# A change to a kernel

A Trainium2 kernel in raw Bass. Each change is traced through the code before it is run; then its result is given, and at the end why.

## The inputs

From the reference program:

~~~python
D_MODEL = 1024
BATCH = 1
SEQ = 512
DEPTH = 2
N_EVEN = (DEPTH + 1) // 2
N_ODD = DEPTH // 2
EPS = 1e-6
NEG_INF = -1e30
A_GROUPS = 4
A_GROUP_DIM = 128
A_CHUNK = 128
A_WIDTH = A_GROUPS * A_GROUP_DIM
B_HEADS = 8
B_KV_HEADS = 2
B_HEAD_DIM = 64
B_WIDTH = B_HEADS * B_HEAD_DIM
B_KV_WIDTH = B_KV_HEADS * B_HEAD_DIM
CMP_BLOCK = 32
CMP_STRIDE = 16
CMP_HIDDEN = 128
SLC_BLOCK = 64
SLC_TOPK = 16
WINDOW = 512
Q_BLOCK = 128
N_BRANCH = 3
MIX_WIDTH = A_WIDTH + B_WIDTH
EVEN_IN = 2 * A_WIDTH + B_WIDTH + 6 * B_KV_WIDTH + N_BRANCH * B_HEADS
EVEN_SPLITS = [int(c) for c in np.cumsum([A_WIDTH, A_WIDTH, B_WIDTH] + [B_KV_WIDTH] * 6)]
C_HEADS = 8
C_HEAD_DIM = 128
C_WIDTH = C_HEADS * C_HEAD_DIM
C_CHUNK = 64
ODD_IN = 4 * C_WIDTH
P_HEADS = 8
P_QDIM = 256
P_NKEYS = 128
P_TOPK = 16
P_EXPERTS = P_NKEYS * P_NKEYS
P_TOK_BLOCK = 128
kernel_name = "hybrid_gmlp_nsa_hgrn2_peer"
_drawn_inputs = setup_inputs
def setup_inputs(seed: int = 0) -> dict:
    key = jax.random.key(seed)
    ks = jax.random.split(key, 24)
    nrm = lambda k, shape, sc: jax.random.normal(k, shape, jnp.float32) * sc
    gain = lambda k, shape: 1.0 + 0.02 * jax.random.normal(k, shape, jnp.float32)
    return {
        "x": nrm(ks[0], (BATCH, SEQ, D_MODEL), 1.0),
        "norm_mix": gain(ks[1], (DEPTH, D_MODEL)),
        "norm_ffn": gain(ks[2], (DEPTH, D_MODEL)),
        "final_norm": gain(ks[3], (D_MODEL,)),
        "even_w_in": nrm(ks[4], (N_EVEN, D_MODEL, EVEN_IN), D_MODEL ** -0.5),
        "gmlp_ln_w": gain(ks[5], (N_EVEN, A_WIDTH)),
        "gmlp_w_s": nrm(ks[6], (N_EVEN, A_GROUPS, A_CHUNK, A_CHUNK), A_CHUNK ** -0.5),
        "gmlp_b_s": gain(ks[7], (N_EVEN, A_GROUPS, A_CHUNK)),
        "nsa_cmp_pos": nrm(ks[8], (N_EVEN, CMP_BLOCK, B_HEAD_DIM), 0.1),
        "nsa_ck_w1": nrm(ks[9], (N_EVEN, CMP_BLOCK * B_HEAD_DIM, CMP_HIDDEN), (CMP_BLOCK * B_HEAD_DIM) ** -0.5),
        "nsa_ck_w2": nrm(ks[10], (N_EVEN, CMP_HIDDEN, B_HEAD_DIM), CMP_HIDDEN ** -0.5),
        "nsa_cv_w1": nrm(ks[11], (N_EVEN, CMP_BLOCK * B_HEAD_DIM, CMP_HIDDEN), (CMP_BLOCK * B_HEAD_DIM) ** -0.5),
        "nsa_cv_w2": nrm(ks[12], (N_EVEN, CMP_HIDDEN, B_HEAD_DIM), CMP_HIDDEN ** -0.5),
        "even_w_out": nrm(ks[13], (N_EVEN, MIX_WIDTH, D_MODEL), MIX_WIDTH ** -0.5),
        "odd_w_in": nrm(ks[14], (N_ODD, D_MODEL, ODD_IN), D_MODEL ** -0.5),
        "hgrn_lower_bounds": nrm(ks[15], (DEPTH, C_WIDTH), 0.1),
        "hgrn_norm_w": gain(ks[16], (N_ODD, C_WIDTH)),
        "odd_w_out": nrm(ks[17], (N_ODD, C_WIDTH, D_MODEL), C_WIDTH ** -0.5),
        "peer_w_q": nrm(ks[18], (DEPTH, D_MODEL, P_HEADS * P_QDIM), D_MODEL ** -0.5),
        "peer_keys": nrm(ks[19], (DEPTH, P_HEADS, 2, P_NKEYS, P_QDIM // 2), (P_QDIM // 2) ** -0.5),
        "peer_u": nrm(ks[20], (DEPTH, P_EXPERTS, D_MODEL), D_MODEL ** -0.5),
        "peer_v": nrm(ks[21], (DEPTH, P_EXPERTS, D_MODEL), P_HEADS ** -0.5),
    }
def setup_inputs(seed=0):
    import zlib
    import numpy as np
    out = dict(_drawn_inputs(seed))
    spreads = {}
    factors = {'final_norm': 3.001, 'gmlp_ln_w': 2.728, 'hgrn_lower_bounds': 4.699, 'hgrn_norm_w': 3.397}
    for name, (base, spread) in spreads.items():
        noise = np.random.default_rng([zlib.crc32(name.encode()), seed]).standard_normal(out[name].shape)
        drawn = base * np.exp(spread * noise) if base else spread * noise
        out[name] = __import__('jax').numpy.asarray(drawn.astype(out[name].dtype))
    for name, factor in factors.items():
        out[name] = (out[name] * factor).astype(out[name].dtype)
    return out
~~~

## The kernel

This version passes the check below. Parts that the changes do not touch are left out, as marked.

~~~python
import concourse.bass as bass
from concourse import mybir
from contextlib import ExitStack
D_MODEL = 1024
SEQ = 512
DEPTH = 2
P = 128
TB = SEQ // P
KC = D_MODEL // P
EPS = 1e-6
NEG = -1e30
A_GROUPS = 4
B_HEADS = 8
HD = 64
CMP_BLOCK = 32
CMP_STRIDE = 16
N_CMP = (SEQ - CMP_BLOCK) // CMP_STRIDE + 1
# ... lines 18 to 20 left out
C_HEADS = 8
LEVELS = 7
P_HEADS = 8
TOPK = 16
NKEYS = 128
ROW = 2 * D_MODEL
NBUF = 8
GRP = 4
class Event:
    def __init__(self, sem, prime=2):
        self.sem, self.prime = sem, prime
# ... lines 32 to 35 left out
        self.eng, self.sem, self.n = eng, sem, 0
# ... lines 37 to 43 left out
def build(nc, x, wcol_mix, w_ffn, w_fin, w_even, ln_w, ws_t, b_s, pos, ck1, ck2, cv1, cv2, w_out_e,
# ... lines 45 to 50 left out
    AXX = mybir.AxisListType.X
    ds = bass.ds
    with ExitStack() as ctx:
        def sb(name, shape, dt=fp32):
            return ctx.enter_context(nc.sbuf_tensor(name, shape, dt))
# ... lines 56 to 58 left out
        def event(name, prime=2):
            e = Event(sem(name), prime)
            events.append(e)
            return e
        RA = sb("region_a", [P, KC * W_EVEN])
        RG = sb("region_g", [P, NBUF * ROW])
        RH = sb("region_h", [P, KC * SEQ])
        RC = sb("region_c", [P, 5632])
        X = sb("x_res", [P, TB + 1, D_MODEL])
        ident_z = sb("ident_z", [P, 2 * P])
        ident = ident_z[:, 0:P]
# ... lines 70 to 77 left out
        PS = ctx.enter_context(nc.psum_tensor("ps", [P, 8, 512], fp32))
        def carve(region, at, *shape):
            n = 1
            for s in shape:
                n *= s
            v = region[:, at:at + n]
            if len(shape) == 2:
                v = v.rearrange("p (a b) -> p a b", a=shape[0])
            if len(shape) == 3:
                v = v.rearrange("p (a b c) -> p a b c", a=shape[0], b=shape[1])
            return v
# ... lines 89 to 99 left out
        hT = carve(RH, 0, KC, SEQ)
        We = carve(RA, 0, KC, W_EVEN)
        tg = taker(RG)
        w_out_sb = tg(KC, D_MODEL)
# ... lines 104 to 106 left out
        vcd = tg(2, SEQ)
        tc = taker(RC)
        xnS = tc(2, D_MODEL)
        kT = tc(2, SEQ)
        vsw = tc(TB, 2, P)
        gates = tc(TB, 24)
        gu = tc(SEQ)
        gv = tc(SEQ)
        kvc = X[:, TB, :].rearrange("p (a b) -> p a b", a=2)
        alibi_c = tc(TB, N_CMP)
        valid_c = tc(TB, N_CMP)
        bs_sb = sb("bs_sb", [P, A_GROUPS])
        mean = sb("mean", [P, 4])
        w2s = sb("w2s", [P, 2, HD])
        pos_sb = sb("pos_sb", [P, CMP_BLOCK // 2])
        posb = sb("posb", [P, 2])
        hid = sb("hid", [P, 2, 2 * N_CMP])
        kcmp = sb("kcmp", [P, N_CMP])
# ... lines 125 to 144 stand in the diff
        wo_odd = carve(RG, 0, KC, D_MODEL)
        og = taker(RG, 8192 + KC * SEQ)
        qs, kk, bb, fg, gs, iS, sigm, ob = (og(SEQ) for _ in range(8))
        oc2 = taker(RC)
        dE = oc2(2, SEQ)
        qE = oc2(2, SEQ)
        kE = oc2(2, SEQ)
        attn = oc2(SEQ)
        kdT = oc2(SEQ)
        qd = oc2(SEQ)
        kd = oc2(SEQ)
        eb = oc2(SEQ)
        Sst = sb("state", [P, TB - 1, P])
        hgw = X[:, TB, :]
        lb = sb("lb", [P, 2, 8])
        lbst = sb("lbst", [P, 2, 2])
        lbraw = sb("lbraw", [P, 2, 8])
        wq = carve(RA, 0, KC, 2 * D_MODEL)
# ... lines 163 to 199 left out
        x_in, we_in, small_in, w1_in, wout_in = (sem(n) for n in ("x_in", "we_in", "small_in", "w1_in", "wout_in"))
        dup_in = sem("dup_in")
        wq_in, ffn_in, lb_in = sem("wq_in"), sem("ffn_in"), sem("lb_in")
        slab_in = [sem("slab_in0"), sem("slab_in1")]
        fin_in, stored = sem("fin_in"), [sem("stored0"), sem("stored1")]
        ss_ready, rs_ready = event("ss_ready"), event("rs_ready")
        xn_ready, xT_done, hT_ready = event("xn_ready"), event("xT_done"), event("hT_ready")
        fm_done, fm_out = event("fm_done"), event("fm_out")
        tm_done, uv_out, vsw_out = event("tm_done"), event("uv_out"), event("vsw_out")
        ln_ss, ln_rs, ln_done = event("ln_ss"), event("ln_rs"), event("ln_done")
        mix_done, a_ready, aT_done, aT_out = event("mix_done"), event("a_ready"), event("aT_done"), event("aT_out")
        posb_done, posb_out, hid_done, hid_out, cmp_done, cmp_out = (
            event(n) for n in ("posb_done", "posb_out", "hid_done", "hid_out", "cmp_done", "cmp_out"))
        q_staged, gate_sig = event("q_staged"), event("gate_sig")
        sc_done, z_ready, ec_ready, pc_ready, p_ready, pT_done, pT_out, pv_done, o_ready = (
# ... lines 215 to 220 stand in the diff
            event(n) for n in ("sig_ready", "fg_ready", "lf_ready", "dd_ready", "e_ready", "qe_ready",
                               "ke_ready", "lv_out"))
        lv_done = event("lv_done", 4)
        og_final = event("og_final")
        i_out, kds_ready, ebe_ready, kd_ready, kdT_done, kdT_out, kv_done, s_ready, oi_done, osq_ready = (
            event(n) for n in ("i_out", "kds_ready", "ebe_ready", "kd_ready", "kdT_done", "kdT_out", "kv_done",
                               "s_ready", "oi_done", "osq_ready"))
        oss_ready, ors_ready, og_ready, ogT_done, ogT_out = (
            event(n) for n in ("oss_ready", "ors_ready", "og_ready", "ogT_done", "ogT_out"))
        qk_ready = event("qk_ready")
        pxn_ready, pxT_done, pxT_out = event("pxn_ready"), event("pxT_done"), event("pxT_out")
        rq_done, rq_out, rqT_done, rqT_out, rs_done, rs_out = (
            event(n) for n in ("rq_done", "rq_out", "rqT_done", "rqT_out", "rs_done", "rs_out"))
        routed, gexp_in, gexp_out = event("routed"), event("gexp_in"), event("gexp_out")
        dots_ready, gelu_ready, w_ready, diag_ready = (
            event(n) for n in ("dots_ready", "gelu_ready", "w_ready", "diag_ready"))
        slot_done = event("slot_done", NBUF)
# ... lines 238 to 240 left out
        def after(eng, ev, n):
            v = ev.at(n)
            if isinstance(v, int):
                eng.wait_ge(ev.sem, v)
            else:
                r = eng.to_reg(v)
                eng.wait_ge(primed, 1)
                eng.wait_ge(ev.sem, r)
        def reached(eng, s, v):
            if isinstance(v, int):
                eng.wait_ge(s, v)
            else:
                r = eng.to_reg(v)
                eng.wait_ge(primed, 1)
                eng.wait_ge(s, r)
        def bc(ap, n):
            shape = list(ap.shape)
            return ap.unsqueeze(len(shape)).broadcast_to(shape + [n])
# ... lines 259 to 262 left out
        UNITS = 8
        def unit(i):
            return i // 2, i % 2
        LAYER_SLOTS = TB * P_HEADS * TOPK
        LAYER_UNITS = TB * P_HEADS
        @block.sync
        def _(sp):
            for e in events:
                sp.sem_inc(e.sem, e.prime)
            sp.sem_inc(primed, 1)
            sp.dma_start(X[:, 0:TB, :], x.rearrange("(b p) d -> p b d", p=P)).then_inc(x_in, 16)
# ... lines 274 to 276 left out
            sp.dma_start(ws_sb, ws_t).then_inc(small_in, 16)
            sp.dma_start(pos_sb[:], pos).then_inc(small_in, 16)
            sp.dma_start(w2s[:, 0, :], ck2).then_inc(small_in, 16)
            sp.dma_start(w2s[:, 1, :], cv2).then_inc(small_in, 16)
# ... lines 281 to 287 stand in the diff
                    src = kvc[g * HD:(g + 1) * HD, kv, :]
# ... lines 289 to 296 stand in the diff
            sp.dma_start(wrow, w_ffn[0:1, :].partition_broadcast(P)).then_inc(ffn_in, 16)
            after(sp, acc_out, TB - 1)
            sp.dma_start(hgw, hg_w.partition_broadcast(P)).then_inc(lb_in, 16)
            sp.dma_start(slab[:, 0, :], w_odd[0]).then_inc(slab_in[0], 16)
            sp.dma_start(slab[:, 1, :], w_odd[1]).then_inc(slab_in[1], 16)
            sp.dma_start(wq, w_q[1]).then_inc(wq_in, 16)
            sp.dma_start(keysT, keys[1]).then_inc(wq_in, 16)
            with sp.Fori(0, C_HEADS // 2 - 1) as hp:
                for e in range(2):
                    after(sp, pr_done, hp * 2 + e)
                    sp.dma_start(slab[:, e, :], w_odd[ds(hp * 2 + (e + 2), 1)].rearrange("o p n -> (o p) n")
                                 ).then_inc(slab_in[e], 16)
            after(sp, pr_done, C_HEADS - 1)
            sp.dma_start(wo_odd, w_out_o).then_inc(wout_in, 16)
# ... lines 311 to 320 left out
        def _(pool):
# ... lines 322 to 328 left out
            pool.sem_inc(half_set, 1)
# ... lines 330 to 359 left out
            pool.sem_inc(consts, 1)
# ... lines 361 to 365 left out
            pool.sem_inc(rs_ready.sem, 1)
            for tb in range(TB):
                after(pool, ln_ss, tb)
                inverse_root(mean[:], rstd[:, 4:8], 4, P)
                pool.sem_inc(ln_rs.sem, 1)
            def peer(layer):
                after(pool, ss_ready, 1 + 2 * layer)
                inverse_root(stat[:, 0:TB], rstd[:, 0:TB], TB, D_MODEL)
                pool.sem_inc(rs_ready.sem, 1)
# ... lines 375 to 388 left out
            pool.sem_inc(rs_ready.sem, 1)
            link.reset()
            with pool.Fori(0, C_HEADS) as h:
                for lev in range(LEVELS):
# ... lines 393 to 397 left out
                    k_ = kk.rearrange(left, h=2, l=n)[:, :, 0, :]
                    e_ = dE[:, lev % 2, :].rearrange(left, h=2, l=n)[:, :, 0, :]
                    g.tensor_tensor(o_, k_, e_, ALU.mult).then_inc(ke_ready.sem, 1)
                after(pool, oss_ready, h)
                inverse_root(mean[:], rstd[:, 4:8], 4, P)
                pool.sem_inc(ors_ready.sem, 1)
# ... lines 404 to 407 left out
            pool.sem_inc(rs_ready.sem, 1)
        @block.scalar
        def _(act):
# ... lines 411 to 414 left out
            for ch in range(8):
                after(act, fm_done, ch)
                dst = qT[:, ch, :] if ch < 4 else (kvc[:, ch - 4, :] if ch < 6 else kT[:, ch - 6, :])
                a.activation(dst, PS[:, 6 + ch % 2, :], ACT.Copy).then_inc(fm_out.sem, 1)
            for tb in range(TB):
# ... lines 420 to 425 left out
                a.activation(gates[:, tb, :], PS[:, 3 * (tb % 2) + 2, 256:280], ACT.Copy).then_inc(vsw_out.sem, 1)
                after(act, aT_done, tb)
                a.activation(mixT[:, 0:4, tb * P:(tb + 1) * P], v3(PS[:, 7, :], 4), ACT.Copy).then_inc(aT_out.sem, 1)
            after(act, vsw_out, TB - 1)
            link(a.activation(gates.rearrange("p a b -> p (a b)"), gates.rearrange("p a b -> p (a b)"), ACT.Sigmoid))
            act.sem_inc(gate_sig.sem, 1)
            after(act, posb_done, 0)
            link(a.activation(posb[:], PS[:, 0, 0:2], ACT.Copy))
            after(act, hid_done, 0)
            for kv in range(2):
                i = a.activation(hid[:, kv, :], PS[:, 1, kv * 64:kv * 64 + 2 * N_CMP], ACT.Gelu_apprx_tanh,
                                 bias=posb[:, kv:kv + 1])
            i.then_inc(hid_out.sem, 1)
            after(act, cmp_done, 0)
            a.activation(kcmp[:], PS[:, 2, 0:N_CMP], ACT.Copy)
            a.activation(vcmp[:], PS[0:N_CMP, 3, 0:2 * HD], ACT.Copy).then_inc(cmp_out.sem, 1)
            with act.Fori(0, 4) as c:
# ... lines 443 to 467 stand in the diff
                        exps(i + 1)
                after(act, oT_done, c)
                a.activation(mixT[:, ds(c + 4, 1), :].rearrange("p a b -> p (a b)"), PS[:, 4, :],
                             ACT.Copy).then_inc(oT_out.sem, 1)
            def peer(layer):
                U0, R0, S0, B0 = layer * LAYER_UNITS, layer * (LAYER_UNITS + 1), layer * LAYER_SLOTS, layer * (TB + 1)
                G0 = S0 // GRP
                def route(r):
                    after(act, rq_done, r)
                    a.activation(q_sb, v3(PS[:, 4, 0:256], 2), ACT.Copy).then_inc(rq_out.sem, 1)
                    after(act, rqT_done, r)
                    a.activation(qT_sb, v3(PS[:, 5, 0:256], 2), ACT.Copy).then_inc(rqT_out.sem, 1)
                def soft(r):
                    after(act, gexp_in, r)
                    a.activation(gexp, best, ACT.Exp, bias=gstat[:, 0:1],
                                 accum_out=gstat[:, 1:2]).then_inc(gexp_out.sem, 1)
                def diags(e, grp_index, slot_index, grp):
                    after(act, w_ready, grp_index)
                    for k in range(grp * GRP, grp * GRP + GRP):
                        after(act, slot_done, slot_index + (k - NBUF))
                        a.activation(diag[:, k % NBUF, :], ident, ACT.Copy,
                                     scale=wts[:, e * TOPK + k:e * TOPK + k + 1]).then_inc(diag_ready.sem, 1)
                after(act, pxT_done, B0)
                for j in range(2):
                    i = a.activation(hTb[:, 4 * j:4 * j + 4, :], v3(PS[:, 2 + j, :], 4), ACT.Copy)
                i.then_inc(pxT_out.sem, 1)
                route(R0)
                soft(R0)
                def pair(b, u, last):
                    for e in range(2):
                        if last and e == 1:
                            after(act, pxT_done, b + (B0 + 1))
                            after(act, rq_done, u + (R0 + 1))
                            for j in range(2):
                                i = a.activation(hTb[:, 4 * j:4 * j + 4, :], v3(PS[:, 2 + j, :], 4), ACT.Copy)
                            i.then_inc(pxT_out.sem, 1)
                        route(u + (e + 1 + R0))
                        for grp in range(TOPK // GRP):
                            gi = u * (TOPK // GRP) + (e * (TOPK // GRP) + grp + G0)
                            after(act, dots_ready, gi)
                            q0 = e * TOPK + grp * GRP
# ... lines 509 to 515 stand in the diff
                    pair(b, b * P_HEADS + (P_HEADS - 2), True)
            peer(0)
            link.reset()
            link(a.activation(lb[:, 0, :], lb[:, 1, :], ACT.Sigmoid))
            act.sem_inc(lf_ready.sem, 1)
            with act.Fori(0, C_HEADS // 2) as hp:
                for e in range(2):
                    h = hp * 2 + e
                    after(act, pr_done, h)
                    after(act, og_ready, h - 1)
# ... lines 526 to 528 left out
                    a.activation(v3(iS, 4), gi[:, :, 0:P], ACT.Copy).then_inc(i_out.sem, 1)
                    a.activation(v3(dE[:, 1, :], 4), gi[:, :, P:2 * P], ACT.Sigmoid).then_inc(sig_ready.sem, 1)
                    after(act, fg_ready, h)
                    a.activation(bb, fg, ACT.Ln).then_inc(lf_ready.sem, 1)
                    for lev in range(LEVELS):
                        after(act, dd_ready, h * LEVELS + lev)
                        a.activation(dE[:, lev % 2, :], dE[:, lev % 2, :], ACT.Exp).then_inc(e_ready.sem, 1)
                    after(act, kds_ready, h)
# ... lines 537 to 543 stand in the diff
                    a.activation(mixT[:, ds(h, 1), :].rearrange("p a b -> p (a b)"), PS[:, 7, :],
                                 ACT.Copy).then_inc(ogT_out.sem, 1)
            peer(1)
        @block.vector
        def _(dve):
# ... lines 549 to 552 left out
            link(v.memset(slope[:, 0:1], 4.0))
            link(v.memset(slope[:, 1:2], 0.25))
            link(v.tensor_tensor(lb[:, 1, :], lbraw[:, 1, :], lbraw[:, 0, :], ALU.subtract))
            dve.wait_ge(x_in, 16)
            def squares(n):
                for tb in range(TB):
                    link(v.tensor_tensor_reduce(out=xnS[:, tb % 2, :], in0=X[:, tb, :], in1=X[:, tb, :], scale=1.0,
                                                scalar=0.0, op0=ALU.mult, op1=ALU.add, accum_out=stat[:, tb:tb + 1]))
                dve.sem_inc(ss_ready.sem, 1)
            def normed_transposed(layer):
                dve.wait_ge(half_set, 1)
                for tb in range(TB):
# ... lines 565 to 569 left out
                    v.tensor_tensor(hT[:, :, tb * P:(tb + 1) * P],
                                    PS[:, 0:2, :].rearrange("p a (b c) -> p (a b) c", b=4),
                                    bc(wcol[:, layer, :], P), ALU.mult).then_inc(hT_ready.sem, 1)
# ... lines 573 to 576 left out
            for tb in range(TB):
# ... lines 578 to 581 left out
                link(v.tensor_tensor(v3(gvn, 4), v3(gv, 4), bc(mean[:], P), ALU.subtract))
                link(v.tensor_tensor(gsq, gvn, gvn, ALU.mult))
                link(v.tensor_reduce(mean[:], v3(gsq, 4), AXX, ALU.add))
                dve.sem_inc(ln_ss.sem, 1)
                link(v.tensor_tensor(gvn, gvn, lnw, ALU.mult))
                after(dve, ln_rs, tb)
                v.tensor_tensor(v3(gvn, 4), v3(gvn, 4), bc(rstd[:, 4:8], P), ALU.mult).then_inc(ln_done.sem, 1)
                after(dve, mix_done, tb)
                for gr in range(A_GROUPS):
                    last = v.scalar_tensor_tensor(gsq[:, gr * P:(gr + 1) * P], PS[:, 6, gr * P:(gr + 1) * P],
                                                  bs_sb[:, gr:gr + 1], gu[:, gr * P:(gr + 1) * P], ALU.add, ALU.mult)
                last.then_inc(a_ready.sem, 1)
                after(dve, aT_done, tb)
            link.reset()
            after(dve, gate_sig, 0)
            gview = gates.rearrange("p b (e c r) -> p b e c r", e=2, c=4)
# ... lines 598 to 645 stand in the diff
                for tb in range(TB):
                    n = layer * TB + tb
                    after(dve, wo_done, n)
                    p = 2 * (tb % 2)
                    v.tensor_tensor(X[:, tb, :].rearrange("p (a b) -> p a b", a=2),
                                    X[:, tb, :].rearrange("p (a b) -> p a b", a=2), PS[:, p:p + 2, :], ALU.add
# ... lines 652 to 654 left out
            def peer(layer):
                U0, R0, S0, B0 = layer * LAYER_UNITS, layer * (LAYER_UNITS + 1), layer * LAYER_SLOTS, layer * (TB + 1)
# ... lines 657 to 661 left out
                def prologue(b):
# ... lines 663 to 665 left out
                    dve.sem_inc(pxn_ready.sem, 1)
# ... lines 667 to 672 left out
                def scores_in(r):
                    after(dve, rs_done, r)
                    link(v.tensor_copy(s1, v3(PS[:, 6, 0:256], 2)))
                    dve.sem_inc(rs_out.sem, 1)
                    top16(vtop[:, 0, :], itop[:, 0, :], s1[:, 0, :], s2[:, 0, :])
                def second_half():
                    top16(vtop[:, 1, :], itop[:, 1, :], s1[:, 1, :], s2[:, 1, :])
                    link(v.tensor_copy(itopf, itop))
                def candidates(r):
# ... lines 682 to 684 left out
                    dve.sem_inc(gexp_in.sem, 1)
# ... lines 686 to 696 left out
                def gates_of(e, r):
# ... lines 698 to 700 left out
                    dve.sem_inc(routed.sem, 1)
                link(v.tensor_copy(rsb[:], rstd[:, 0:1]))
                link(v.scalar_tensor_tensor(XN2, X[:, 0, :], rsb[:], wrow, ALU.mult, ALU.mult))
                dve.sem_inc(pxn_ready.sem, 1)
# ... lines 705 to 710 left out
                def pair(b, u, last):
                    for e in range(2):
# ... lines 713 to 715 left out
                        for grp in range(TOPK // GRP):
                            gi = u * (TOPK // GRP) + (e * (TOPK // GRP) + grp + G0)
                            for k in range(grp * GRP, grp * GRP + GRP):
                                buf = k % NBUF
                                rounds = TOPK // NBUF
                                reached(dve, gathered[buf],
                                        u * (16 * rounds) + 16 * (rounds * (U0 + e) + k // NBUF + 1))
                                q = e * TOPK + k
                                i = v.tensor_tensor_reduce(out=gath[:, buf, 0:D_MODEL], in0=gath[:, buf, 0:D_MODEL],
                                                           in1=XN, scale=1.0, scalar=0.0, op0=ALU.mult, op1=ALU.add,
                                                           accum_out=dots[:, q:q + 1])
                            link(i)
                            dve.sem_inc(dots_ready.sem, 1)
                            after(dve, gelu_ready, gi)
                            q0 = e * TOPK + grp * GRP
                            v.tensor_tensor(wts[:, q0:q0 + GRP], gact[:, q0:q0 + GRP],
# ... lines 732 to 742 stand in the diff
                with dve.Fori(0, TB) as b:
                    link(v.tensor_copy(XN, XN2))
                    link.reset()
                    with dve.Fori(0, P_HEADS // 2 - 1) as hp:
                        pair(b, b * P_HEADS + hp * 2, False)
                    pair(b, b * P_HEADS + (P_HEADS - 2), True)
                    after(dve, acc_done, b + layer * TB)
                    xb = X[:, ds(b, 1), :].rearrange("p a (c d) -> p (a c) d", c=2)
                    link(v.tensor_tensor(xb, xb, PS[:, 0:2, :], ALU.add))
                    dve.sem_inc(acc_out.sem, 1)
# ... lines 753 to 766 left out
            with dve.Fori(0, C_HEADS // 2) as hp:
                for e in range(2):
# ... lines 769 to 775 left out
                    dve.sem_inc(fg_ready.sem, 1)
# ... lines 777 to 780 left out
                    dve.sem_inc(qk_ready.sem, 1)
# ... lines 782 to 784 left out
                    def distance(lev):
# ... lines 786 to 793 left out
                        v.tensor_tensor(d_[:, :, 1, :], b_[:, :, 1, :], ref, ALU.subtract).then_inc(dd_ready.sem, 1)
                    def evacuate(lev):
# ... lines 796 to 798 left out
                        dve.sem_inc(lv_out.sem, 1)
                    distance(0)
                    for lev in range(LEVELS):
                        n = 1 << lev
                        if lev + 1 < LEVELS:
                            distance(lev + 1)
                        after(dve, e_ready, h * LEVELS + lev)
                        if lev >= 2:
                            after(dve, lv_done, h * (LEVELS + 1) + (lev - 2))
                        v.tensor_tensor(qE[:, lev % 2, :].rearrange(halves, h=2, l=n)[:, :, 1, :],
                                        qs.rearrange(halves, h=2, l=n)[:, :, 1, :],
                                        dE[:, lev % 2, :].rearrange(halves, h=2, l=n)[:, :, 1, :], ALU.mult
                                        ).then_inc(qe_ready.sem, 1)
                        if lev:
                            evacuate(lev - 1)
                    link(v.tensor_tensor(v3(kd, 4), bc(v3(bb, 4)[:, :, P - 1], P), v3(bb, 4), ALU.subtract))
                    dve.sem_inc(kds_ready.sem, 1)
                    evacuate(LEVELS - 1)
                    evacuate(LEVELS)
                    after(dve, ebe_ready, h)
                    link(v.tensor_tensor(kd, kk, kd, ALU.mult))
# ... lines 820 to 829 stand in the diff
                    dve.sem_inc(oss_ready.sem, 1)
                    link(v.tensor_tensor(v3(ob, 4), v3(PS[:, 6, :], 4), v3(gs, 4), ALU.mult))
                    after(dve, ors_ready, h)
                    v.tensor_tensor(v3(ob, 4), v3(ob, 4), bc(rstd[:, 4:8], P), ALU.mult).then_inc(og_ready.sem, 1)
# ... lines 834 to 840 left out
            for b in range(TB):
# ... lines 842 to 844 left out
                v.scalar_tensor_tensor(dst, X[:, b, :], rstd[:, b:b + 1], wfin, ALU.mult, ALU.mult
                                       ).then_inc(og_final.sem, 1)
        @block.tensor
        def _(pe):
# ... lines 849 to 895 left out
            pe.wait_ge(w1_in, 32)
# ... lines 897 to 905 left out
            for kv, src in ((0, kcd), (1, vcd)):
                for j in range(J):
                    sv = src[:, :, 2 * j:2 * j + CMP_STRIDE * (N_CMP - 1) + 1:CMP_STRIDE]
                    i = t.matmul(PS[:, 1, kv * 64:kv * 64 + 2 * N_CMP].rearrange("p (a b) -> p a b", a=2),
                                 w1[:, kv, j * P:(j + 1) * P], sv, start=j == 0, stop=j == J - 1)
            i.then_inc(hid_done.sem, 1)
            after(pe, hid_out, 0)
            for g_ in range(2):
                t.matmul(PS[g_ * HD:(g_ + 1) * HD, 2, 0:N_CMP], w2s[:, 0, :], hid[:, 0, g_ * N_CMP:(g_ + 1) * N_CMP],
                         start=True, stop=True)
                i = t.matmul(PS[0:N_CMP, 3, g_ * HD:(g_ + 1) * HD], hid[:, 1, g_ * N_CMP:(g_ + 1) * N_CMP],
                             w2s[:, 1, :], start=True, stop=True)
            i.then_inc(cmp_done.sem, 1)
            after(pe, cmp_out, 0)
            after(pe, aT_out, TB - 1)
            with pe.Fori(0, 4) as c:
                after(pe, q_staged, c)
# ... lines 923 to 958 stand in the diff
                    i = t.transpose(PS[:, 4, qb * P:(qb + 1) * P], ot[:, qb * P:(qb + 1) * P], ident)
                i.then_inc(oT_done.sem, 1)
            def project_out(layer, w):
                pe.wait_ge(wout_in, 16 * (layer + 1))
                for tb in range(TB):
                    n = layer * TB + tb
                    after(pe, wo_out, n - 2)
                    for j in range(2):
                        for c in range(KC):
                            i = t.matmul(PS[:, 2 * (tb % 2) + j, :], mixT[:, c, tb * P:(tb + 1) * P],
                                         w[:, c, j * 512:(j + 1) * 512], start=c == 0, stop=c == KC - 1)
                    i.then_inc(wo_done.sem, 1)
            after(pe, oT_out, 3)
            project_out(0, w_out_sb)
            def peer(layer):
                U0, R0, S0, B0 = layer * LAYER_UNITS, layer * (LAYER_UNITS + 1), layer * LAYER_SLOTS, layer * (TB + 1)
# ... lines 975 to 1018 left out
                route(R0, 0)
                with pe.Fori(0, TB) as b:
                    after(pe, acc_out, b + (layer * TB - 1))
                    zero_products(True, False)
                    with pe.Fori(0, P_HEADS // 2 - 1) as hp:
                        pair(b, b * P_HEADS + hp * 2, hp * 2, False)
                    pair(b, b * P_HEADS + (P_HEADS - 2), P_HEADS - 2, True)
                    zero_products(False, True).then_inc(acc_done.sem, 1)
            peer(0)
# ... lines 1028 to 1050 stand in the diff
                            after(pe, qe_ready, h * LEVELS + lev)
                            after(pe, ke_ready, h * LEVELS + lev)
                            q_, k_ = qE[:, lev % 2, :], kE[:, lev % 2, :]
                        else:
                            q_, k_ = qs, kk
                        for tb in range(TB):
# ... lines 1057 to 1072 stand in the diff
                        o = PS[:, 6, tb * P:(tb + 1) * P]
                        if tb:
                            t.matmul(o, qd[:, tb * P:(tb + 1) * P], Sst[:, tb - 1, :], start=True, stop=False)
# ... lines 1076 to 1086 stand in the diff
def kernel(**inputs):
    import numpy as np
    import concourse.bacc as bacc
    from concourse import mybir as mb
    from concourse.bass_utils import run_bass_kernel_spmd as run
# ... lines 1092 to 1142 left out
~~~

## The check

Each version is built for the chip and then run in the instruction-level simulator with its race detector on. The run must end, and the outputs must be finite and agree with the reference within bounds. A version can fail by a data race, a semaphore race, a deadlock, NaN or inf, wrong values, a read of memory that it has not written, or a refusal by the build. The simulator fills memory that was never written with NaN and refuses most reads of bytes that still belong to an earlier tile. The race detector takes semaphore waits and drains, with what follows from them, as order. Queue order serves between TensorE's matmuls and transposes, except in the row-tile case below; on another engine it does not order a compute instruction's write after an earlier compute instruction's read, whatever the distance. It also counts as data races, when nothing orders them, two engines on one PSUM bank and 32-partition quadrant, reads included; two matmuls from different row tiles of one tiling mode into one bank and quadrant; and two Pool instructions in which different Q7 cores both read or both write the same 16 partitions, the cores being counted from each operand's start partition. A wait on an engine's compute instruction covers its earlier compute instructions. Most reads of SBUF or PSUM bytes last written under another tensor's name are refused, padding included.

## Change 1, to the kernel above

~~~diff
--- before.py
+++ after.py
@@ -125,20 +125,21 @@
         vcmp = sb("vcmp", [N_CMP, 2 * HD])
         slope = sb("slope", [P, 2])
         gst = sb("gst", [P, TB, 2, 3])
-        zc = sb("zc", [P, 2, N_CMP])
-        pc = sb("pc", [P, 2, N_CMP])
-        nmax = sb("nmax", [P, 2, 3])
-        sums = sb("sums", [P, 2, 3])
-        coef = sb("coef", [P, 3])
-        pcT = sb("pcT", [N_CMP, 2, P])
+        nmax = sb("nmax", [P, 2, 2])
+        sums = sb("sums", [P, 2, 2])
+        coef = sb("coef", [P, 2])
+        cmax = sb("cmax", [P, 2, TB])
+        csum = sb("csum", [P, 2, TB])
         ws_sb = carve(RG, 8192 + 4 * SEQ, 4, P)
         lnw = carve(RG, 8192 + 5 * SEQ, SEQ)
         gsq = carve(RG, 8192 + 6 * SEQ, SEQ)
         gvn = carve(RG, 8192 + 7 * SEQ, SEQ)
-        w1 = carve(RH, 0, 2, CMP_BLOCK // 2 * P)
+        w1 = carve(RG, 0, 2, CMP_BLOCK // 2 * P)
         zs = carve(RH, 0, 2, 2 * SEQ)
         ps_ = carve(RH, 4 * SEQ, 2, 2 * SEQ)
         pTs = carve(RC, 0, 2, 2 * SEQ)
+        pcT = X[0:N_CMP, TB, :].rearrange("p (a b c) -> p a b c", a=2, b=TB)
+        pc = carve(RG, 8192 + KC * SEQ + 4 * SEQ, 2, TB, N_CMP)
         qst = gu
         ot = gv
         slab = carve(RG, 0, 2, KC * 512)
@@ -215,6 +216,7 @@
             event(n) for n in ("sc_done", "z_ready", "ec_ready", "pc_ready", "p_ready", "pT_done", "pT_out",
                                "pv_done", "o_ready"))
         oT_done, oT_out = event("oT_done"), event("oT_out")
+        cs_done, pcT_done, pcT_out = event("cs_done"), event("pcT_done"), event("pcT_out")
         wo_done, wo_out = event("wo_done"), event("wo_out")
         pr_done = event("pr_done")
         sig_ready, fg_ready, lf_ready, dd_ready, e_ready, qe_ready, ke_ready, lv_out = (
@@ -281,7 +283,8 @@
             sp.dma_start(lbraw[:], lbs).then_inc(small_in, 16)
             sp.dma_start(We[:, :, TM_ALL:W_EVEN], w_even[:, :, TM_ALL:W_EVEN]).then_inc(we_in, 16)
             sp.dma_start(We[:, :, 0:TM_ALL], w_even[:, :, 0:TM_ALL]).then_inc(we_in, 16)
-            sp.dma_start(w_out_sb, w_out_e).then_inc(wout_in, 16)
+            sp.dma_start(w1[:, 0, :], ck1).then_inc(w1_in, 16)
+            sp.dma_start(w1[:, 1, :], cv1).then_inc(w1_in, 16)
             after(sp, fm_out, 7)
             for kv, dst in ((0, kcd), (1, vcd)):
                 for g in range(2):
@@ -289,8 +292,8 @@
                     sp.dma_start(dst[0:HD, g, :], src).then_inc(dup_in, 16)
                     sp.dma_start(dst[HD:P, g, 0:SEQ - 1], src[:, 1:SEQ]).then_inc(dup_in, 16)
             after(sp, tm_done, TB - 1)
-            sp.dma_start(w1[:, 0, :], ck1).then_inc(w1_in, 16)
-            sp.dma_start(w1[:, 1, :], cv1).then_inc(w1_in, 16)
+            after(sp, hid_done, 0)
+            sp.dma_start(w_out_sb, w_out_e).then_inc(wout_in, 16)
             sp.dma_start(wq, w_q[0]).then_inc(wq_in, 16)
             sp.dma_start(keysT, keys[0]).then_inc(wq_in, 16)
             after(sp, wo_out, TB - 1)
@@ -443,25 +446,28 @@
                 after(act, sc_done, c * UNITS - 1)
                 i = a.activation(qst, qT[:, ds(c, 1), :].rearrange("p a b -> p (a b)"), ACT.Copy)
                 i.then_inc(q_staged.sem, 1)
+                after(act, z_ready, c * (UNITS + 1))
+                a.activation(pc.rearrange("p a b c -> p (a b c)"), pc.rearrange("p a b c -> p (a b c)"), ACT.Exp,
+                             scale=0.125).then_inc(ec_ready.sem, 1)
                 def exps(i):
                     qb, e = unit(i)
                     par, nk = i % 2, (qb + 1) * P
-                    after(act, z_ready, c * UNITS + i)
+                    after(act, z_ready, c * (UNITS + 1) + (i + 1))
                     after(act, pT_done, c * UNITS + (i - 2))
-                    a.activation(pc[:, par, :], zc[:, par, :], ACT.Exp, bias=nmax[:, par, 2:3],
-                                 scale=0.125).then_inc(ec_ready.sem, 1)
                     for br in range(2):
                         last = a.activation(ps_[:, par, br * SEQ:br * SEQ + nk], zs[:, par, br * SEQ:br * SEQ + nk],
                                             ACT.Exp, bias=nmax[:, par, br:br + 1], scale=0.125,
                                             accum_out=sums[:, par, br:br + 1])
                     last.then_inc(p_ready.sem, 1)
                 exps(0)
+                after(act, pcT_done, c)
+                a.activation(pcT[:, :, :, :].rearrange("p a b c -> p a (b c)"),
+                             PS[0:N_CMP, 6:8, :], ACT.Copy).then_inc(pcT_out.sem, 1)
                 for i in range(UNITS):
                     qb, e = unit(i)
                     par, nk = i % 2, (qb + 1) * P
                     after(act, pT_done, c * UNITS + i)
                     after(act, pv_done, c * UNITS + (i - 2))
-                    a.activation(pcT[:, par, :], PS[0:N_CMP, 6 + par, 256:384], ACT.Copy)
                     a.activation(pTs[:, par, :].rearrange("p (a b) -> p a b", a=2)[:, :, 0:nk], PS[:, 4:6, 0:nk],
                                  ACT.Copy).then_inc(pT_out.sem, 1)
                     if i + 1 < UNITS:
@@ -509,7 +515,8 @@
                             a.activation(gact[:, q0:q0 + GRP], dots[:, q0:q0 + GRP], ACT.Gelu_apprx_tanh
                                          ).then_inc(gelu_ready.sem, 1)
                             diags(e, gi, u * TOPK + (e * TOPK + S0), grp)
-                        soft(u + (e + 1 + R0))
+                            if grp == 1:
+                                soft(u + (e + 1 + R0))
                 with act.Fori(0, TB) as b:
                     with act.Fori(0, P_HEADS // 2 - 1) as hp:
                         pair(b, b * P_HEADS + hp * 2, False)
@@ -537,7 +544,7 @@
                     a.activation(eb, bb, ACT.Exp)
                     a.activation(kd, kd, ACT.Exp).then_inc(ebe_ready.sem, 1)
                     after(act, kdT_done, h)
-                    a.activation(kdT, PS[:, 0, :], ACT.Copy).then_inc(kdT_out.sem, 1)
+                    a.activation(kdT, PS[:, 6, :], ACT.Copy).then_inc(kdT_out.sem, 1)
                     after(act, oi_done, h)
                     a.activation(v3(sigm, 4), v3(PS[:, 6, :], 4), ACT.Square).then_inc(osq_ready.sem, 1)
                     after(act, ogT_done, h)
@@ -598,48 +605,56 @@
             with dve.Fori(0, 4) as c:
                 for e in range(2):
                     link(v.tensor_copy(gst[:, :, e, :], gates[:, :, ds(c * 3 + 12 * e, 3)]))
+                after(dve, cs_done, c)
+                for e in range(2):
+                    link(v.scalar_tensor_tensor(pc[:, e, :, :], alibi_c, slope[:, e:e + 1],
+                                                PS[:, 4 + e, 0:TB * N_CMP].rearrange("p (a b) -> p a b", a=TB),
+                                                ALU.mult, ALU.add))
+                pc3 = pc.rearrange("p a b c -> p (a b) c")
+                cm, cs = cmax[:].rearrange("p a b -> p (a b)"), csum[:].rearrange("p a b -> p (a b)")
+                link(v.tensor_reduce(cm, pc3, AXX, ALU.max))
+                link(v.tensor_tensor(pc3, pc3, bc(cm, N_CMP), ALU.subtract))
+                dve.sem_inc(z_ready.sem, 1)
                 def biased(i):
                     qb, e = unit(i)
                     par, nk = i % 2, (qb + 1) * P
                     after(dve, sc_done, c * UNITS + i)
                     after(dve, p_ready, c * UNITS + (i - 2))
                     z = zs[:, par, :].rearrange("p (a b) -> p a b", a=2)[:, :, 0:nk]
-                    v.scalar_tensor_tensor(zc[:, par, :], alibi_c[:, qb, :], slope[:, e:e + 1],
-                                           PS[:, 6 + par, 192:192 + N_CMP], ALU.mult, ALU.add)
                     link(v.scalar_tensor_tensor(z, bmid(alibi[:, SEQ - nk:SEQ], 2), slope[:, e:e + 1],
                                                 PS[:, 2 * par:2 * par + 2, 0:nk], ALU.mult, ALU.add))
-                    v.tensor_reduce(nmax[:, par, 2:3], zc[:, par, :], AXX, ALU.max)
-                    link(v.tensor_reduce(nmax[:, par, 0:2], z, AXX, ALU.max))
+                    link(v.tensor_reduce(nmax[:, par, :], z, AXX, ALU.max))
                     link(v.tensor_scalar(nmax[:, par, :], nmax[:, par, :], -0.125, None, ALU.mult))
                     dve.sem_inc(z_ready.sem, 1)
                 def combine(i):
                     qb, e = unit(i)
                     par = i % 2
+                    after(dve, p_ready, c * UNITS + i)
+                    link(v.reciprocal(coef[:], sums[:, par, :]))
+                    link(v.tensor_tensor(coef[:], coef[:], gst[:, qb, e, 1:3], ALU.mult))
                     after(dve, pv_done, c * UNITS + i)
-                    link(v.tensor_scalar(coef[:], sums[:, par, :], 1e-30, None, ALU.max))
-                    link(v.reciprocal(coef[:], coef[:]))
-                    link(v.tensor_tensor(coef[:, 0:2], coef[:, 0:2], gst[:, qb, e, 1:3], ALU.mult))
-                    link(v.tensor_tensor(coef[:, 2:3], coef[:, 2:3], gst[:, qb, e, 0:1], ALU.mult))
                     o = v3(ot, 4)[:, qb, e * HD:(e + 1) * HD]
                     pv = PS[:, 6 + par, 0:192].rearrange("p (a b) -> p a b", a=3)
                     link(v.tensor_scalar(o, pv[:, 0, :], coef[:, 0:1], None, ALU.mult))
                     link(v.scalar_tensor_tensor(o, pv[:, 1, :], coef[:, 1:2], o, ALU.mult, ALU.add))
-                    link(v.scalar_tensor_tensor(o, pv[:, 2, :], coef[:, 2:3], o, ALU.mult, ALU.add))
+                    link(v.scalar_tensor_tensor(o, pv[:, 2, :], csum[:, e, qb:qb + 1], o, ALU.mult, ALU.add))
                     dve.sem_inc(o_ready.sem, 1)
                 after(dve, oT_done, c - 1)
                 biased(0)
+                after(dve, ec_ready, c)
+                vb = valid_c.rearrange("p b n -> p (b n)")
+                for e in range(2):
+                    pe_ = pc[:, e, :, :].rearrange("p b n -> p (b n)")
+                    link(v.tensor_tensor(pe_, pe_, vb, ALU.mult))
+                dve.sem_inc(pc_ready.sem, 1)
+                link(v.tensor_reduce(cs, pc3, AXX, ALU.add))
+                link(v.tensor_scalar(cs, cs, 1e-30, None, ALU.max))
+                link(v.reciprocal(cs, cs))
+                link(v.tensor_tensor(csum[:], csum[:], gst[:, :, :, 0].rearrange("p b e -> p e b"), ALU.mult))
                 for i in range(UNITS):
-                    qb, e = unit(i)
-                    par = i % 2
-                    after(dve, ec_ready, c * UNITS + i)
-                    v.tensor_tensor_reduce(out=pc[:, par, :], in0=pc[:, par, :], in1=valid_c[:, qb, :], scale=1.0,
-                                           scalar=0.0, op0=ALU.mult, op1=ALU.add, accum_out=sums[:, par, 2:3]
-                                           ).then_inc(pc_ready.sem, 1)
-                    if i:
-                        combine(i - 1)
                     if i + 1 < UNITS:
                         biased(i + 1)
-                combine(UNITS - 1)
+                    combine(i)
                 link(v.tensor_scalar(slope[:], slope[:], 0.5, None, ALU.mult))
                 link.reset()
             def residual(layer):
@@ -732,11 +747,9 @@
                                             gate[:, e, grp * GRP:grp * GRP + GRP], ALU.mult).then_inc(w_ready.sem, 1)
                             if grp == 0:
                                 scores_in(r)
+                                second_half()
                             if grp == 1:
-                                second_half()
-                            if grp == 2:
                                 candidates(r)
-                            if grp == 3:
                                 chosen(1 - e)
                                 gates_of(1 - e, r)
                         link.reset()
@@ -820,10 +833,10 @@
                     link(v.tensor_tensor(qd, qs, eb, ALU.mult))
                     dve.sem_inc(kd_ready.sem, 1)
                     after(dve, kv_done, h)
-                    link(v.tensor_copy(Sst[:, 0, :], PS[:, 1, 0:P]))
+                    link(v.tensor_copy(Sst[:, 0, :], PS[:, 7, 0:P]))
                     for b in (1, 2):
                         link(v.scalar_tensor_tensor(Sst[:, b, :], Sst[:, b - 1, :], v3(eb, 4)[:, b, P - 1:P],
-                                                    PS[:, 1, b * P:(b + 1) * P], ALU.mult, ALU.add))
+                                                    PS[:, 7, b * P:(b + 1) * P], ALU.mult, ALU.add))
                     dve.sem_inc(s_ready.sem, 1)
                     after(dve, osq_ready, h)
                     link(v.tensor_reduce(mean[:], v3(sigm, 4), AXX, ALU.add))
@@ -923,36 +936,48 @@
                 def scores(i):
                     qb, e = unit(i)
                     par, nk = i % 2, (qb + 1) * P
-                    after(pe, z_ready, c * UNITS + (i - 2))
-                    after(pe, o_ready, c * UNITS + (i - 2))
+                    after(pe, z_ready, c * (UNITS + 1) + (i - 1) if i >= 2 else c * (UNITS + 1) + (i - 2))
                     r = slice(e * HD, (e + 1) * HD)
                     for br in range(2):
-                        t.matmul(PS[:, 2 * par + br, 0:nk], qst[r, qb * P:(qb + 1) * P], kT[r, br, 0:nk],
-                                 start=True, stop=True)
-                    t.matmul(PS[:, 6 + par, 192:192 + N_CMP], qst[r, qb * P:(qb + 1) * P], kcmp[r, :],
-                             start=True, stop=True).then_inc(sc_done.sem, 1)
+                        k_ = t.matmul(PS[:, 2 * par + br, 0:nk], qst[r, qb * P:(qb + 1) * P], kT[r, br, 0:nk],
+                                      start=True, stop=True)
+                    k_.then_inc(sc_done.sem, 1)
                 after(pe, oT_out, c - 1)
+                after(pe, o_ready, c * UNITS - 1)
+                for i in range(UNITS):
+                    qb, e = unit(i)
+                    r = slice(e * HD, (e + 1) * HD)
+                    k_ = t.matmul(PS[:, 4 + e, qb * N_CMP:(qb + 1) * N_CMP], qst[r, qb * P:(qb + 1) * P],
+                                  kcmp[r, :], start=True, stop=True)
+                k_.then_inc(cs_done.sem, 1)
                 scores(0)
+                scores(1)
+                after(pe, pc_ready, c)
+                for i in range(UNITS):
+                    qb, e = unit(i)
+                    k_ = t.transpose(PS[0:N_CMP, 6 + e, qb * P:(qb + 1) * P], pc[:, e, qb, :], ident)
+                k_.then_inc(pcT_done.sem, 1)
+                after(pe, pcT_out, c)
                 for i in range(UNITS):
                     qb, e = unit(i)
                     par = i % 2
-                    if i + 1 < UNITS:
+                    if 1 <= i < UNITS - 1:
                         scores(i + 1)
                     after(pe, p_ready, c * UNITS + i)
-                    after(pe, pc_ready, c * UNITS + i)
                     after(pe, pT_out, c * UNITS + (i - 1))
                     for br in range(2):
                         for kt in range(qb + 1):
-                            t.transpose(PS[:, 4 + br, kt * P:(kt + 1) * P],
-                                        ps_[:, par, br * SEQ + kt * P:br * SEQ + (kt + 1) * P], ident)
-                    t.transpose(PS[0:N_CMP, 6 + par, 256:384], pc[:, par, :], ident).then_inc(pT_done.sem, 1)
+                            k_ = t.transpose(PS[:, 4 + br, kt * P:(kt + 1) * P],
+                                             ps_[:, par, br * SEQ + kt * P:br * SEQ + (kt + 1) * P], ident)
+                    k_.then_inc(pT_done.sem, 1)
                     after(pe, pT_out, c * UNITS + i)
+                    after(pe, o_ready, c * UNITS + (i - 2))
                     for br in range(2):
                         for kt in range(qb + 1):
                             t.matmul(PS[:, 6 + par, br * HD:(br + 1) * HD],
                                      pTs[:, par, br * SEQ + kt * P:br * SEQ + (kt + 1) * P],
                                      vsw[:, kt, br, e * HD:(e + 1) * HD], start=kt == 0, stop=kt == qb)
-                    t.matmul(PS[:, 6 + par, 2 * HD:3 * HD], pcT[:, par, :], vcmp[:, e * HD:(e + 1) * HD],
+                    t.matmul(PS[:, 6 + par, 2 * HD:3 * HD], pcT[:, e, qb, :], vcmp[:, e * HD:(e + 1) * HD],
                              start=True, stop=True).then_inc(pv_done.sem, 1)
                 after(pe, o_ready, c * UNITS + (UNITS - 1))
                 for qb in range(TB):
@@ -1028,23 +1053,37 @@
             after(pe, acc_out, TB - 1)
             transposes(1)
             after(pe, hT_ready, 2 * TB - 1)
-            with pe.Fori(0, C_HEADS // 2) as hp:
+            def projections(W, part, parts):
+                todo = [(j, None, c) for c in range(KC) for j in range(2)]
+                todo += [(None, tb, c) for tb in range(TB) for c in range(KC)]
+                cost = [2 if tb is None else 1 for _, tb, _ in todo]
+                last, done = None, 0
+                for (j, tb, c), w_ in zip(todo, cost):
+                    mine = done * parts // sum(cost) == part
+                    done += w_
+                    if not mine:
+                        continue
+                    if tb is None:
+                        last = t.matmul(PS[:, j, :], W[:, c, j * P:(j + 1) * P], hT[:, c, :],
+                                        start=c == 0, stop=c == KC - 1)
+                    else:
+                        last = t.matmul(PS[:, 2 + tb // 2, (tb % 2) * 256:(tb % 2 + 1) * 256],
+                                        hT[:, c, tb * P:(tb + 1) * P], W[:, c, 256:512],
+                                        start=c == 0, stop=c == KC - 1)
+                if part == parts - 1:
+                    last.then_inc(pr_done.sem, 1)
+            SHARES = LEVELS + 1 + 4
+            def head_pair(hp, final):
                 for e in range(2):
                     h = hp * 2 + e
-                    W = slab[:, e, :].rearrange("p (c n) -> p c n", c=KC)
-                    reached(pe, slab_in[e], hp * 16 + 16)
-                    after(pe, s_ready, h - 1)
-                    after(pe, og_ready, h - 1)
-                    for j in range(2):
-                        for c in range(KC):
-                            t.matmul(PS[:, j, :], W[:, c, j * P:(j + 1) * P], hT[:, c, :],
-                                     start=c == 0, stop=c == KC - 1)
-                    for tb in range(TB):
-                        for c in range(KC):
-                            i = t.matmul(PS[:, 2 + tb // 2, (tb % 2) * 256:(tb % 2 + 1) * 256],
-                                         hT[:, c, tb * P:(tb + 1) * P], W[:, c, 256:512],
-                                         start=c == 0, stop=c == KC - 1)
-                    i.then_inc(pr_done.sem, 1)
+                    W = slab[:, 1 - e, :].rearrange("p (c n) -> p c n", c=KC)
+                    more = not (final and e == 1)
+                    def share(n):
+                        if more:
+                            projections(W, n, SHARES)
+                    if more:
+                        reached(pe, slab_in[1 - e], hp * 16 + 16 * (1 + e))
+                        after(pe, qk_ready, h)
                     for lev in range(LEVELS + 1):
                         after(pe, lv_out, h * (LEVELS + 1) + (lev - 2))
                         if lev < LEVELS:
@@ -1057,16 +1096,20 @@
                             i = t.matmul(PS[:, 4 + lev % 2, tb * P:(tb + 1) * P], k_[:, tb * P:(tb + 1) * P],
                                          q_[:, tb * P:(tb + 1) * P], start=True, stop=True)
                         i.then_inc(lv_done.sem, 1)
+                        share(lev)
                     after(pe, kd_ready, h)
+                    after(pe, og_ready, h - 1)
                     for tb in range(TB):
-                        i = t.transpose(PS[:, 0, tb * P:(tb + 1) * P], kd[:, tb * P:(tb + 1) * P], ident)
+                        i = t.transpose(PS[:, 6, tb * P:(tb + 1) * P], kd[:, tb * P:(tb + 1) * P], ident)
                     i.then_inc(kdT_done.sem, 1)
+                    share(LEVELS + 1)
                     after(pe, kdT_out, h)
-                    after(pe, i_out, h)
+                    after(pe, ogT_out, h - 1)
                     for tb in range(TB):
-                        i = t.matmul(PS[:, 1, tb * P:(tb + 1) * P], kdT[:, tb * P:(tb + 1) * P],
+                        i = t.matmul(PS[:, 7, tb * P:(tb + 1) * P], kdT[:, tb * P:(tb + 1) * P],
                                      iS[:, tb * P:(tb + 1) * P], start=True, stop=True)
                     i.then_inc(kv_done.sem, 1)
+                    share(LEVELS + 2)
                     after(pe, s_ready, h)
                     after(pe, lv_out, h * (LEVELS + 1) + LEVELS)
                     for tb in range(TB):
@@ -1076,11 +1119,17 @@
                         i = t.matmul(o, attn[:, tb * P:(tb + 1) * P], iS[:, tb * P:(tb + 1) * P],
                                      start=tb == 0, stop=True)
                     i.then_inc(oi_done.sem, 1)
+                    share(LEVELS + 3)
+                    share(LEVELS + 4)
                     after(pe, og_ready, h)
-                    after(pe, ogT_out, h - 1)
                     for tb in range(TB):
                         i = t.transpose(PS[:, 7, tb * P:(tb + 1) * P], ob[:, tb * P:(tb + 1) * P], ident)
                     i.then_inc(ogT_done.sem, 1)
+            reached(pe, slab_in[0], 16)
+            projections(slab[:, 0, :].rearrange("p (c n) -> p c n", c=KC), 0, 1)
+            with pe.Fori(0, C_HEADS // 2 - 1) as hp:
+                head_pair(hp, False)
+            head_pair(C_HEADS // 2 - 1, True)
             after(pe, ogT_out, C_HEADS - 1)
             project_out(1, wo_odd)
             peer(1)
~~~

### Trace

1. Hunks in order.
 - Compressed-branch buffers: `zc`, the old `pc` and the old `pcT` go; `cmax` and `csum` come; `nmax`, `sums` and `coef` shrink. `w1` moves from RH to RG at 0. `pcT` becomes a view of `X[0:31, TB, :]`, and `pc` sits at RG 14336 (248 words).
 - Events `cs_done`, `pcT_done`, `pcT_out`.
 - SP: `w1` loads early, `w_out_sb` loads after `hid_done`.
 - ScalarE attention: one exp of `pc` per `c`, one `pcT` copy from banks 6 and 7.
 - ScalarE peer: `soft` moves to group 1. HGRN `kdT` is read from bank 6.
 - VectorE attention: a batched compressed softmax, a reordered loop. Peer: earlier `second_half`, `candidates`, `chosen`, `gates_of`. HGRN states read bank 7.
 - TensorE attention: batched compressed scores in banks 4 and 5, transposes into banks 6 and 7. HGRN: the next head's projections are cut into 12 shares.

2. Is RG 0..4095 free for `w1`? `w_out_sb` spans 0..8191 and was formerly loaded at this point, so nothing printed uses those words. `w_out_sb` now follows `after(sp, hid_done, 0)`. TensorE's last `w1` read carries `hid_done`, and earlier `w1` reads precede it on that queue. That closes the overwrite. `hid_done` needs `dup_in` and `w1_in`, both issued earlier on SP, so no cycle forms.

3. Whose bytes does `pc` cover? `og` starts at 8192+4096, so `pc` is 2048 words later, at 14336. Lines 104 to 106 are left out. With 8192 words for `w_out_sb`, 4096 for `mixT`, 2048 for `qT` and 1024 each for `kcd` and `vcd`, RG's 16384 words would be full and `pc` would lie on `kcd`. `kcd` is dead after the hid matmuls. The first `pc` write follows `after(dve, cs_done, c)`, later in TensorE order. The parent name stays `region_g`.

4. `pcT` covers `kvc`, whose readers are the `dup_in` DMAs feeding `kcd`/`vcd`. ScalarE writes `pcT` only after `pcT_done`, behind the matmuls that consumed those copies. `hgw` is loaded there after `acc_out`. Size: 2*4*128 = 1024 words, exactly one row of X.

5. `z_ready` counting: VectorE increments 9 times per `c`. The compressed one has index 9c, `biased(i)` has 9c+1+i. ScalarE waits 9c, then 9c+i+1: matching. `scores(i)` for i=2 waits 9c+1, which is `biased(0)`, the reader of banks 0 and 1. For i=7 it waits 9c+6, `biased(5)`. For i=0 it waits 9c-2 and for i=1 9c-1, the previous `c`'s `biased(6)` and `biased(7)`; at c=0 the prime of 2 meets them.

6. Does the attention loop deadlock? At c=0, TensorE issues the compressed scores, `scores(0)` and `scores(1)`, then waits `pc_ready`. VectorE biases and reduces, signals 0, runs `biased(0)`, then waits `ec_ready`. ScalarE exps `pc`, runs `exps(0)`, waits `pcT_done`. VectorE masks and signals `pc_ready`; TensorE transposes; ScalarE copies. At i=0, `pT_done` 0, `pT_out` 0, `pv_done` 0 follow; VectorE's `biased(1)` precedes `combine(0)`, so `exps(1)` is fed. At i=4, `scores(5)` needs `biased(3)`, `biased(5)` needs `p_ready` 3, and `exps(5)` needs `biased(5)` and `pT_done` 3. At i=7 no score is issued. Every wait has an earlier producer.

7. Banks 4 and 5: could compressed scores meet a reader? ScalarE's last `oT` read is covered by `after(pe, oT_out, c - 1)`, and its pair copies by `pT_out`. VectorE's read of them ends before `pc_ready`, which TensorE awaits before any transpose into 4 and 5. Rows 0..63 go to bank 4 and rows 64..127 to bank 5, so the two row tiles do not share a bank. For c=0, `aT_out` TB-1 and `cmp_out` cover the earlier consumers.

8. Banks 6 and 7: the transposes follow `after(pe, o_ready, c * UNITS - 1)`, and the first `pv` follows `pcT_out`. Later `pv(i)` awaits `o_ready` i-2, the last reader of its bank. The removed wait in `scores` is therefore replaced where the bank is rewritten.

9. SBUF reuse across units: `sums[par]` is rewritten by `exps(i)`, which waits `biased(i)`. VectorE runs `combine(i-2)` before `biased(i)`, so the old read is over. `zs` and `nmax` wait `p_ready` i-2. `pc` of the next `c` is written after `cs_done`, behind the old transposes in TensorE order; ScalarE's use ended at `ec_ready`. `csum` and `coef` stay on VectorE under `link`. `qst` is rewritten after the last `sc_done`, issued after the compressed scores.

10. Values: subtracting the maximum, then exp with scale 0.125, equals the old bias form. The product with `valid_c`, the 1e-30 floor, the reciprocal and gate column 0 remain. The window and selected sums contain exp(0), so they need no floor. `gst[:, :, :, 0]` permuted to [P, 2, 4] matches `csum`. `pcT[:, e, qb, :]` is [31, 128] against `vcmp` [31, 64].

11. Peer: could `soft` at group 1 hang? ScalarE has done gelu and diags of group 1, so VectorE has its gelu, passes `w_ready`, and `candidates` raises `gexp_in`; `gates_of` then takes `gexp_out`. Could an earlier `chosen(1-e)` overwrite live indices? Its argument names the other half, whose gathers were finished before this unit's dots. The bodies are left out, but the printed calls index by half.

12. HGRN shares: cost 16*2+32 = 64, and `SHARES` = 7+1+4 = 12. Parts 0..7 are the levels, 8 to 11 the other four. Done=63 gives 63*12//64 = 11, so `last` exists in the final part. Banks 0 and 1 hold separate groups, and the groups in 2 and 3 run one after another. The zero region is per bank, as the Trainium skill's PSUM page says, so interleaving `j` clears nothing live.

13. Are banks 0..3 read by others while head h+1 is projected? The guard is `after(pe, qk_ready, h)`. ScalarE reads `gi` before `sig_ready`. VectorE's `fg` and q/k lines before `qk_ready` are left out; the names indicate that they consume these banks and signals first. Nothing printed after `qk_ready` reads banks 0..3 for head h. The dropped `i_out` wait follows through the same chain; for head 7, through `qe_ready`.

14. Banks 6 and 7 in HGRN: `kdT` waits `og_ready` h-1, after both bank 6 readers. `kv` waits `ogT_out` h-1, the bank 7 reader. Output matmuls follow `kdT_out`, and the transposed output follows `s_ready`.

15. Slabs: for hp=0, e=0 the wait on slab 1 is 16; e=1 waits slab 0 for 32, head 2, loaded after `pr_done` 0. For hp=2, e=1 it is 64, head 6. The last pair's e=0 waits slab 1 for 64, head 7; e=1 projects nothing. `wo_odd` follows `pr_done` 7, after the last slab read. SBUF use shrinks.

16. Weighing: no fault is established. The riskiest new access is the projection into banks 0..3 during the preceding head, closed by `after(pe, qk_ready, h)` with a remainder in left-out VectorE lines. The forecast is a pass.

Verdict before the run: it passes the check (chance of passing: 80 in 100).

### Result

The version passed the check.

## Why change 1 passed

A near version failed with a data race:

~~~text
PsumBankConflict: PSUM bank conflict (core 0): PE WRITE(ps) and the earlier PE WRITE(ps) both use PSUM bank 5, partitions 0-31, and nothing orders them: the earlier instruction is PE instruction #293 and engine PE is only synchronized with PE instructions through #292. PSUM collision: two Tensor Engine matmuls from different row tiles (stationary operands at SBUF partitions 0 and 64, tiling mode 64x128) write the same PSUM bank quadrant (partitions 0-127 and 0-127) without ordering. The PE array runs different row tiles of one tiling mode concurrently; on trn2 this is NRT error 1004 (PSUM_COLLISION) at 4 or more fp32 columns per matmul and silently wrong sums at 1-2 columns.
[cut]
~~~

From that version to this one:

~~~diff
--- before.py
+++ after.py
@@ -609,5 +609,5 @@
                 for e in range(2):
                     link(v.scalar_tensor_tensor(pc[:, e, :, :], alibi_c, slope[:, e:e + 1],
-                                                PS[:, 5, e * P:e * P + TB * N_CMP].rearrange("p (a b) -> p a b", a=TB),
+                                                PS[:, 4 + e, 0:TB * N_CMP].rearrange("p (a b) -> p a b", a=TB),
                                                 ALU.mult, ALU.add))
                 pc3 = pc.rearrange("p a b c -> p (a b) c")
@@ -948,5 +948,5 @@
                     qb, e = unit(i)
                     r = slice(e * HD, (e + 1) * HD)
-                    k_ = t.matmul(PS[:, 5, e * P + qb * N_CMP:e * P + (qb + 1) * N_CMP], qst[r, qb * P:(qb + 1) * P],
+                    k_ = t.matmul(PS[:, 4 + e, qb * N_CMP:(qb + 1) * N_CMP], qst[r, qb * P:(qb + 1) * P],
                                   kcmp[r, :], start=True, stop=True)
                 k_.then_inc(cs_done.sem, 1)
~~~

The easiest place to break is the new batch of eight compressed score matmuls. They issue back to back with `e` alternating, and `r = slice(e * HD, (e + 1) * HD)` puts their operands at partitions 0 or 64, so they are two row tiles of one tiling mode. Nothing waits between them. `PS[:, 4 + e, qb * N_CMP:(qb + 1) * N_CMP]` gives each row tile its own bank, 4 or 5, and VectorE reads the same two banks.

The near version wrote both tiles to bank 5, at columns `e * P + qb * N_CMP`. Disjoint columns did not help: the message names bank 5, stationary operands at partitions 0 and 64, and mode 64x128. The message calls PE instruction #293 the earlier of the two, so it is likely the first `e` = 0 matmul and the other the `e` = 1 one after it; the message does not number the later one.

The deciding rule is in the message and in the Trainium skill's PSUM page: row tiles of one mode may not write one bank and quadrant unordered. At 31 columns the message gives error 1004 on trn2 (chip not run).

Earlier these scores went to `PS[:, 6 + par, 192:192 + N_CMP]`, where `par` = i % 2 equals `e`, so the tiles were apart there too. `scores` keeps tile 0 in banks 0 and 1, tile 64 in 2 and 3.

The trace in hindsight. The forecast was right. Step 7 decided it: "the two row tiles do not share a bank", which the near version's message confirms from the other side. The recount agrees: 248 words at 14336, nine `z_ready` increments per `c`, 12 shares of cost 64, and slab waits up to 64. Step 16 ranked the projections as riskier than this bank split. Steps 3, 11 and 13 rested partly on left-out lines (the RG layout, the `chosen` body, the reads before `qk_ready`); the pass settles them for the simulator. Step 13 argued the dropped `i_out` for heads 0 to 6 through such lines, though `after(pe, kdT_out, h)` closes it in print, since that ScalarE copy is later than the `i_out` one.

To carry over. When score matmuls of two heads at partitions 0 and 64 are batched without waits, check that each row tile writes a PSUM bank of its own; disjoint columns of one bank are not enough.
